# A change to a kernel

A Trainium2 kernel in Tile. Each change is traced through the code before it is run; then its result is given, and at the end why.

## The inputs

From the reference program:

~~~python
D_MODEL = 1024
BATCH = 1
SEQ = 1024
DEPTH = 1
HEAD_DIM = 64
A_Q_HEADS = 8
A_KV_HEADS = 2
A_WIDTH = A_Q_HEADS * HEAD_DIM
A_KV_WIDTH = A_KV_HEADS * HEAD_DIM
WINDOW = 128
BLOCK = 128
B_WIDTH = 256
B_BLOCKS = 4
B_BLOCK_DIM = B_WIDTH // B_BLOCKS
CONV_WIDTH = 4
LRU_C = 8.0
C_HEADS = 4
C_WIDTH = C_HEADS * HEAD_DIM
DECAY_RANK = 32
AICL_RANK = 32
VRES_RANK = 16
C_SHIFT_WIDTH = 3 * C_WIDTH + DECAY_RANK + AICL_RANK
GN_EPS = 64e-5
D_MIX = A_WIDTH + B_WIDTH + C_WIDTH
SPLIT_SIZES = (A_WIDTH, A_KV_WIDTH, A_KV_WIDTH, A_WIDTH,
               B_WIDTH, B_WIDTH,
               C_SHIFT_WIDTH, C_WIDTH)
D_IN = sum(SPLIT_SIZES)
LN_EPS = 1e-5
ALPHA = (2 * DEPTH) ** 0.25
BETA = (8 * DEPTH) ** -0.25
kernel_name = "hybrid_swa_rglru_rwkv7_deepnorm"
_first_inputs = setup_inputs
_narrow_inputs = setup_inputs
~~~

The reference program's inputs, by name, type and shape:

~~~text
x: float32 [1, 1024, 1024]
w_in: float32 [1, 1024, 2880]
w_out: float32 [1, 1024, 1024]
ln_g: float32 [1, 1024]
ln_b: float32 [1, 1024]
attn_sinks: float32 [1, 8]
conv_w: float32 [1, 4, 256]
conv_b: float32 [1, 256]
lru_wa: float32 [1, 4, 64, 64]
lru_ba: float32 [1, 256]
lru_wx: float32 [1, 4, 64, 64]
lru_bx: float32 [1, 256]
lru_lambda: float32 [1, 256]
rwkv_mu: float32 [1, 832]
rwkv_w0: float32 [1, 256]
rwkv_w2: float32 [1, 32, 256]
rwkv_a0: float32 [1, 256]
rwkv_a2: float32 [1, 32, 256]
rwkv_kk: float32 [1, 256]
rwkv_ka: float32 [1, 256]
rwkv_rk: float32 [1, 4, 64]
rwkv_gn_w: float32 [1, 256]
rwkv_gn_b: float32 [1, 256]
rwkv_v0: float32 [0, 256]
rwkv_v1: float32 [0, 256, 16]
rwkv_v2: float32 [0, 16, 256]
~~~

## The kernel

This version passes the check below. Parts that the changes do not touch are left out, as marked.

~~~python
import math
from contextlib import ExitStack
import numpy as np
import concourse.bass as bass
import concourse.tile as tile
from concourse import mybir
from concourse._compat import with_exitstack
F32 = mybir.dt.float32
F32R = mybir.dt.float32r
AF = mybir.ActivationFunctionType
ALU = mybir.AluOpType
AX = mybir.AxisListType
PSUM = bass.MemoryType.PSUM
DRAM = bass.MemoryType.DRAM
NOSYNC = mybir.DependencyInfo(mybir.DependencyClass.NoSync, mybir.DependencyReason.DATA)
D = 1024
SEQ = 1024
T = 512
NK = 8
CH = 64
NC = T // CH
HD = 64
GN_EPS = 64e-5
LN_EPS = 1e-5
ALPHA = 2.0 ** 0.25
CW = 0.5 * math.exp(-0.5)
NEG = -1.0e30
INV = 2
XSB = 7
PVN = 2
C0 = (1, 4, 3, 0, 6, 2, 5)
MM0 = (1, 5, 0, 6, 2, 3, 4)
EV0 = (1, 6, 2, 0, 5, 4, 3)
COPY_V = frozenset((
    "ax101 ax110 bt010 lx00 lx10 pt000 pt003 pt031 pt032 pt101 pt103 pt112 pt131 sb0 sb1 ss10 ss11 u01 "
    "ua0 ub0 va00 vb00 vk0 vt0 vt1 xb10 xb11 "
).split())
YL = (0,)
WARM = 4
PI = 4
PC = 3
NS = 3
NGATE = 2
AHEAD = (5, 2)
LISTED = (
    ["av", "xb0", "gb0", "ak", "xb1", "ga0", "q0", "ga2", "q1", "q2", "ga1", "gb1", "ga3", "q3",
     "gc0+gc1"],
    ["k1", "r1", "xb0", "av", "v0", "v1", "r0", "gb0", "ak", "q1", "q0", "gb1", "xb1", "ga0", "ga1",
     "q2", "q3", "ga3", "ga2", "gc0+gc1"],
)
PSB = (3, 2, 3)
MERGED = (
    "rsrrrrrrrrrrrrrrrrdrrrssrrrssssssssddddrdddcdrddddrdddldrddddrdddlllllldrddddrdddadrdddddrddlddrdddd"
    "rddddrddddrddaaababcbbcddrddddrrrrrdddrdddrdddrdaaababcbbddrdddrdddraaababdddrdddrddccbbcdrdddrdddrd"
    "llllllddrdddrdddrdddrdddrddaaababcbbcdrdddrdddrdddrdddrdddrdddrrrrrrrrsdddddrrrrrddddddddddddddddldd"
    "ddddddcddddddddddddddddddddddddrrrrrrrrrrrrssrrrssssssssoddddrddddrllllllddddrddddraddddrddddrddddrd"
    "dddraaadbabacbabababdddrddddrddddrddddrllldlllloodddrddddrccbbddddrrrrrdddrdcddrdddrdddraaababcbbddd"
    "rdddrddaaabaoobdrdddrdddrdddrdddrdddrccbbcoodddrdddrddrrrrrrrrrrrrrooooooooo"
)
ISSUED = {}
C_TILES = ["wa", "k0", "k1", "r0", "r1", "v0", "v1"]
B_TILES = ["xb0", "xb1", "gb0", "gb1"]
A_TILES = ["ak", "av", "q0", "ga0", "q1", "ga1", "q2", "ga2", "q3", "ga3"]
TILES = C_TILES + B_TILES + A_TILES + ["gc0", "gc1"]
PAR = {}
_n = 0
for _name, _w in (("mu", 7), ("w0", 2), ("a0", 2), ("kk", 2), ("ka", 2), ("rk", 2),
                  ("gnw", 2), ("gnb", 2), ("cw", 8), ("cb", 2), ("bab", 4),
                  ("lam", 2), ("sink", 8)):
    PAR[_name] = slice(_n, _n + _w)
    _n += _w
NPAR = _n
CON = {}
_n = 0
for _name, _w in (("ident", 128),
                  ("smask", 128), ("prev", 128), ("pmask", 256)):
    CON[_name] = slice(_n, _n + _w)
    _n += _w
NCON = _n
def merge(streams, flags):
    needs = {q: next(g) for q, g in streams.items()}
    for q in MERGED:
        w = needs[q]
        assert w is None or (w in flags if isinstance(w, str) else w()), (q, w)
        needs[q] = next(streams[q], "end")
    assert all(w == "end" for w in needs.values())
class Listed:
    def __init__(self, engine):
        self.engine, self.ins = engine, []
    def __getattr__(self, op):
        def call(*args, **kw):
            self.ins.append(getattr(self.engine, op)(*args, **kw).ins)
        return call
@with_exitstack
def hybrid_kernel(ctx: ExitStack, tc: tile.TileContext, xT, x, w_c, w_t, w_o,
                  par_d, con_d, w2_d, lng_d, lnb_d, out):
    nc = tc.nc
    TE, V, A, P, SQ = (Listed(q) for q in (nc.tensor, nc.vector, nc.scalar, nc.gpsimd, nc.sync))
    flags, cnt = set(), {}
    def on(name):
        return V
    def copy(name, out, src):
        if name in COPY_V:
            V.tensor_copy(out, src)
        else:
            A.copy(out, src)
    def count(name, d=1):
        cnt[name] = cnt.get(name, 0) + d
    def got(name):
        return cnt.get(name, 0)
    def after(n):
        mark = got("dense")
        return lambda: got("dense") >= mark + n or "dense" in flags
    pers = ctx.enter_context(tc.tile_pool(name="pers", bufs=1))
    psum = ctx.enter_context(tc.tile_pool(name="psum", bufs=2, space=PSUM))
    dram = ctx.enter_context(tc.tile_pool(name="dram", bufs=2, space=DRAM))
    PB = dict(zip(("pj", "rw", "g"), PSB))
    def pt(tag, name):
        return psum.tile([128, 512], F32, tag=tag, name=name, bufs=PB[tag])
    def s(pool, tag, shape, bufs, dt=F32, name=None):
        return pool.tile(shape, dt, tag=tag, name=name or tag, bufs=bufs)
    def xh(h, k, which):
        return s(pers, "x", [128, T], 16, F32R, f"x{which}_{h}_{k}")
    def wtile(name):
        return s(pers, "w", [128, 2, 4, 128], 4, F32R, name)
    def raw(shape, name):
        return s(pers, "raw", shape, 4, F32, name)
    def split(src, hi, lo, he, le):
        if he is A:
            A.copy(hi, src)
        else:
            he.tensor_copy(hi, src)
        le.tensor_sub(lo, src, hi.bitcast(F32))
    def mm_wa(ps, w, bh, bl, start, stop):
        if not stop:
            TE.matmul(ps, w, bh, start=start, stop=False)
        TE.matmul(ps[0:64], w[:, 0:64], bl, start=False, stop=False)
        if stop:
            TE.matmul(ps, w, bh, start=False, stop=True)
    def mm3(ps, ah, al, bh, bl, start, stop):
        TE.matmul(ps, ah, bh, start=start, stop=False)
        TE.matmul(ps, ah, bl, start=False, stop=False)
        TE.matmul(ps, al, bh, start=False, stop=stop)
    con = s(pers, "con", [128, NCON], 1)
    par = s(pers, "par", [128, NPAR], 1)
    C = {k: con[:, v] for k, v in CON.items()}
    PR = {k: par[:, v] for k, v in PAR.items()}
    ident = C["ident"]
    XH = [[None] * NK for _ in range(2)]
    XL = [[None] * NK for _ in range(2)]
    def load_x(h, k, he, le, ring):
        r = ring([128, T], f"xr_{h}_{k}")
        SQ.dma_start(r, xT[k * 128:(k + 1) * 128, h * T:(h + 1) * T])
        XH[h][k] = xh(h, k, "h")
        XL[h][k] = xh(h, k, "l")
        split(r, XH[h][k], XL[h][k], he, le)
    start_ps = {i: pt(tg, f"c0_{i}") for i, tg in zip(
        C0, [q for q in ("rw", "g", "pj") for _ in range(PB[q])])}
    st = ctx.enter_context(ExitStack())
    first = st.enter_context(tc.tile_pool(name="first", bufs=1))
    def raw1(shape, name):
        return s(first, "raw1", shape, 12, F32, name)
    def wtile1(shape, name):
        return s(first, "w1", shape, 8, F32R, name)
    hsum = s(pers, "hsum", [128, 128], 1, F32R)
    warm = s(first, "warm", [128, 256], 1)
    V.memset(warm, 0.0)
# ... lines 168 to 171 left out
    for _ in range(WARM):
        TE.matmul(start_ps[6][:, 0:256], warm[:, 0:128], warm, start=True, stop=True)
    P.tensor_copy(hsum, blocks)
    w2s = s(pers, "w2s", [128, 2, 512], 1, F32R)
    w2r = s(first, "w2r", [128, 512], 1)
    for k in range(NK):
# ... lines 178 to 180 left out
        hb, lb = wtile1([128, 384], f"wcbh_{k}"), wtile1([128, 256], f"wcbl_{k}")
        cuts = [slice(0, 128), slice(128, 512)] if k == 0 else [slice(0, 512)]
        load_x(0, k, V, V, raw1)
        for q in cuts:
# ... lines 185 to 202 left out
    st.close()
    dv = s(pers, "dv", [128, 64], 1)
    _o = [0]
    def dcol(w):
        a = dv[:, _o[0]:_o[0] + w]
        _o[0] += w
        return a
    omm, w0h, a0h = dcol(7), dcol(2), dcol(2)
    fs, fb = (dcol(2), dcol(2)), (dcol(2), dcol(2))
# ... lines 212 to 216 left out
    for hd in range(2):
        rs = slice(64 * hd, 64 * hd + 64)
        V.tensor_scalar_mul(fs[hd][rs], PR["kk"][rs], -0.5)
        V.tensor_scalar_mul(fb[hd][rs], PR["kk"][rs], -0.5)
# ... lines 221 to 223 left out
    V.memset(neg, NEG)
    sc = s(pers, "sc", [128, 16], 1)
    nl, al_, e1, t1, t2 = (sc[:, 2 * i:2 * i + 2] for i in range(5))
    ec = s(pers, "ec", [128, 4], 1)
    V.memset(ec[:, 0:2], math.e)
    V.memset(ec[:, 2:4], -0.5)
# ... lines 230 to 240 left out
    V.scalar_tensor_tensor(e1, e1, 2.0, t1, op0=ALU.add, op1=ALU.mult)
    V.tensor_scalar_max(nl, nl, 0.0)
    V.tensor_add(e1, e1, nl)
    V.tensor_scalar_mul(sp4, e1, 4.0)
    V.tensor_scalar_mul(nsp4, e1, -4.0)
    one5 = s(pers, "one5", [128, 2], 1)
    V.memset(one5[:, 0:1], 1.5)
    V.memset(one5[:, 1:2], GN_EPS)
    carry = s(pers, "carry", [128, 8], 1)
    xbc = s(pers, "xbc", [128, 2, 4], 1)
    hlast = s(pers, "hlast", [128, 2], 1)
    V.memset(carry, 0.0)
    V.memset(hlast, 0.0)
    KH = s(pers, "KH", [128, 2, T + 128], 1, F32R)
    KL = s(pers, "KL", [128, 2, T + 128], 1, F32R)
    vtok = s(pers, "vtok", [128, 5, 128], 1)
    YT = [[None] * 8 for _ in range(2)]
    def ytile(h, e):
        YT[h][e] = s(pers, "y", [128, T], 16, F32, f"y_{h}_{e}")
        return YT[h][e]
    wk = ctx.enter_context(tc.tile_pool(name="work", bufs=1, reuse_waits="tile"))
    def wt(tag, shape=(128, T), bufs=1, dt=F32, name=None):
        return s(wk, tag, list(shape), bufs, dt, name)
    GT = {}
    def evac_gate(name, h, ps):
        g = wt("gate", bufs=2, name=f"G_{name}_{h}")
        A.activation(g, ps, AF.Tanh, scale=0.5)
        V.scalar_tensor_tensor(g, g, 1.0, ps, op0=ALU.add, op1=ALU.mult)
        GT[name] = g
    XS = {}
    def evac_c(i, h, ps):
        name = C_TILES[i]
        mu, om, cr = PR["mu"][:, i:i + 1], omm[:, i:i + 1], carry[:, i:i + 1]
        xs = wt("xs", (128, T), XSB, name=f"xs_{name}_{h}")
        if name == "wa":
            t = rt(f"wa_{h}")[0:64]
            A.copy(t, ps[64:128])
            V.tensor_add(t, ps[0:64], t)
            ps, mu, om, cr, xs = t, mu[0:64], om[0:64], cr[0:64], xs[0:64]
        V.tensor_copy(xs[:, 0:1], cr)
        A.activation(xs[:, 1:T], ps[:, 0:T - 1], AF.Copy, scale=mu)
        if h == 0:
            V.tensor_mul(cr, ps[:, T - 1:T], mu)
        V.scalar_tensor_tensor(xs, ps, om, xs, op0=ALU.mult, op1=ALU.add)
        XS[name] = xs
        flags.add(f"{name}_{h}")
    def rt(name, shape=(128, T)):
        return wt("rt", shape, 6, F32, name)
    def head_sum(ps, hi, lo):
        TE.matmul(ps, hsum, hi, start=True, stop=False)
        TE.matmul(ps, hsum, lo, start=False, stop=True)
    def rwkv_prep(h, R):
        xwa = XS["wa"]
        A.activation(xwa[0:32], xwa[0:32], AF.Tanh)
        xs = wt("lt", (128, T + 3), 4, F32R, f"xsp_{h}")[:, 0:T]
        for o in (0, 32):
            A.copy(xs[2 * o:2 * o + 32], xwa[o:o + 32])
            V.tensor_sub(xs[2 * o + 32:2 * o + 64], xwa[o:o + 32], xs[2 * o:2 * o + 32].bitcast(F32))
        def lowrank(p):
            zps = pt("rw", f"z_{h}_{p}"), pt("rw", f"a_{h}_{p}")
            for q in range(2):
                for o, ps in enumerate(zps):
                    rs = slice(64 * o, 64 * o + 64)
                    TE.matmul(ps, w2s[rs, q, p * 128:p * 128 + 128], xs[rs], start=q == 0, stop=q == 1)
            tz = rt(f"tz_{h}_{p}")
            A.activation(tz, zps[0], AF.Tanh, bias=w0h[:, p:p + 1], scale=0.5)
            ta = rt(f"ta_{h}_{p}")
            A.activation(ta, zps[1], AF.Tanh, bias=a0h[:, p:p + 1], scale=0.5)
            return tz, ta
        dS = dram.tile([2, 2, T], F32, tag="dS", name=f"dS_{h}", bufs=2)
        dd = wt("dd", (128, 32), 2, name=f"dd_{h}")
        wc = wt("wc", (128, 16), 2, name=f"wc_{h}")
        R["wc"], R["dd"] = wc, dd
        for p in range(2):
            yield f"k{p}_{h}"
            sq = rt(f"sq_{h}_{p}")
            A.activation(sq, XS[f"k{p}"], AF.Square, scale=PR["kk"][:, p:p + 1])
            sqh = wt("rt", (128, T), 6, F32R, f"sqh_{h}_{p}")
            sql = wt("rt", (128, T), 6, F32R, f"sql_{h}_{p}")
            A.activation(sqh, XS[f"k{p}"], AF.Square, scale=PR["kk"][:, p:p + 1])
            on(f"sq{h}{p}").tensor_sub(sql, sq, sqh.bitcast(F32))
            yield None
            sp = pt("rw", f"ss_{h}_{p}")
            head_sum(sp, sqh, sql)
            copy(f"ss{h}{p}", sq, sp)
            SQ.dma_start(dS[:, p], sq[::64])
# ... lines 327 to 331 left out
        for p in range(2):
# ... lines 333 to 335 left out
            V.tensor_scalar_add(tz, tz, 1.0)
            rst = rt(f"rst_{h}_{p}")
            P.memset(rst, 1.0)
            P.memset(rst[:, ::CH], 0.0)
            cum = rt(f"cum_{h}_{p}")
            V.tensor_tensor_scan(cum, rst, tz, 0.0, op0=ALU.mult, op1=ALU.add)
            W = rt(f"W_{h}_{p}", (128, NC, CH + 1))
# ... lines 343 to 345 left out
            A.activation(cum, cum, AF.Exp, scale=CW)
            V.tensor_copy(wc[:, p * 8:p * 8 + 8].unsqueeze(2), W[:, :, CH:CH + 1])
            AR = wt("AR", (128, NC, 2, CH), 2, name=f"AR_{h}_{p}")
            if p == 0:
                R["BK"] = wt("BKUV", (128, NC, 2, 2, CH), 1, name=f"BK_{h}")
            BK = R["BK"]
            k3 = k.rearrange("p (c t) -> p c t", t=CH)
            yield None
            on(f"ck{h}{p}").tensor_mul(cum, cum, k)
            V.scalar_tensor_tensor(AR[:, :, 0, :], k3, PR["kk"][:, p:p + 1], W[:, :, 0:CH],
                                   op0=ALU.mult, op1=ALU.mult)
            f1 = rt(f"f1_{h}_{p}")
            A.activation(f1, ta, AF.Identity, bias=fb[0][:, p:p + 1], scale=fs[0][:, p:p + 1])
            A.activation(ta, ta, AF.Identity, bias=fb[1][:, p:p + 1], scale=fs[1][:, p:p + 1])
            yield f"r{p}_{h}"
            r = XS[f"r{p}"]
            on(f"ar{h}{p}").tensor_mul(AR[:, :, 1, :], r.rearrange("p (c t) -> p c t", t=CH), W[:, :, 1:CH + 1])
            f13, f23 = (t.rearrange("p (c t) -> p c t", t=CH) for t in (f1, ta))
            V.tensor_mul(BK[:, :, p, 0, :], cum3, f13)
            V.tensor_mul(BK[:, :, p, 1, :], cum3, f23)
            yield None
            V.scalar_tensor_tensor(r, r, PR["rk"][:, p:p + 1], k, op0=ALU.mult, op1=ALU.mult)
            E = on(f"rk{h}{p}")
            E.tensor_mul(r[0:64], r[0:64], ta[0:64])
            E.tensor_mul(r[64:128], r[64:128], f1[64:128])
            R[p] = dict(AR=AR, rk=r)
            flags.add(f"prep_{h}_{p}")
    def rwkv_bonus(h, R):
        for p in range(2):
            yield f"prep_{h}_{p}"
            rk = R[p]["rk"]
            rkh = wt("rt", (128, T), 6, F32R, f"rkh_{h}_{p}")
            rkl = wt("rt", (128, T), 6, F32R, f"rkl_{h}_{p}")
            split(rk, rkh, rkl, A, on(f"bo{h}{p}"))
            yield f"v{p}_{h}"
            bp = pt("rw", f"bo_{h}_{p}")
            head_sum(bp, rkh, rkl)
            y = ytile(h, 6 + p)
            V.tensor_mul(y, bp, XS[f"v{p}"])
            R[p]["y"] = y
            count("bonus")
    def rwkv_scores(h, R):
        X = wt("X", (128, 2, NC, 2, CH), 1, name=f"X_{h}")
        R["X"] = X
        mk = C["smask"]
        mA, mR = (mk[:, q:q + 64].unsqueeze(1).broadcast_to([128, 4, 64]) for q in (0, 64))
        for p in range(2):
            AR, BK = R[p]["AR"], R["BK"]
            R[p]["M"] = []
            for cg in range(2):
                yield f"prep_{h}_{p}" if p + cg < 2 else lambda: got("bonus") > 2 * h
                m = wt("xs", (128, 4, 2, CH), XSB, name=f"M_{h}_{p}_{cg}")
                R[p]["M"].append(m)
                cs = slice(4 * cg, 4 * cg + 4)
                for hd in range(2):
                    if hd:
                        yield None
                    rs = slice(64 * hd, 64 * hd + 64)
                    sp = pt("rw", f"sc_{h}_{p}_{cg}_{hd}")
                    sp3 = sp.rearrange("p (c t) -> p c t", t=128)
                    for c4 in range(4):
                        c = 4 * cg + c4
                        rhs = AR[rs, c]
                        TE.matmul(sp3[:, c4], BK[rs, c, p], rhs, start=True, stop=True)
                    V.tensor_mul(X[:, p, cs, hd], sp3[:, :, 0:64], mA)
                    V.tensor_mul(m[:, :, hd], sp3[:, :, 64:128], mR)
        flags.add(f"sc_{h}")
    def rwkv_inverse(h, R):
        X, dd = R["X"], R["dd"]
        dN = dram.tile([64, 32, 32], F32, tag="dN", name=f"dN_{h}", bufs=2)
        dNv = dN.rearrange("(h z b) s t -> h b s z t", h=2, b=2)
        for hd in range(2):
            for b in range(2):
                r0 = 64 * hd + 32 * b
                SQ.dma_start(dNv[hd, b], X.rearrange("q p c h t -> q (p c) h t")
                                  [r0:r0 + 32, :, hd, 32 * b:32 * b + 32])
        G = wt("G", (128, 32, 32), name=f"G_{h}")
        for q in range(2):
            SQ.dma_start(G[64 * q:64 * q + 64], dN)
        W = rt(f"TW_{h}", (128, 32, 16))
        Wf = W.rearrange("p a b -> p (a b)")
        P.memset(W, 0.0)
        P.memset(Wf[0:64, ::33], 1.0)
        P.memset(Wf[64:128, 16::33], 1.0)
        yield None
        V.tensor_mul(G, G, dd.unsqueeze(2).broadcast_to([128, 32, 32]))
        for sI in range(31):
            n, m = 31 - sI, sI // 2 + 1
            tmp = wt("u0", (128, 136), 2, name=f"it_{h}_{sI}")[:, 0:n * m].rearrange("p (a b) -> p a b", b=m)
            V.tensor_mul(tmp, G[:, sI, sI + 1:32].unsqueeze(2).broadcast_to([128, n, m]),
                         W[:, sI, 0:m].unsqueeze(1).broadcast_to([128, n, m]))
            V.tensor_add(W[:, sI + 1:32, 0:m], W[:, sI + 1:32, 0:m], tmp)
            if sI % INV == INV - 1:
                yield after(PI)
        V.tensor_mul(G[:, 0:16], W.rearrange("p a b -> p b a"), dd.unsqueeze(1).broadcast_to([128, 16, 32]))
        V.tensor_mul(W, W, dd.unsqueeze(2).broadcast_to([128, 32, 16]))
        dT = dram.tile([64, 32, 2, 16], F32, tag="dT", name=f"dT_{h}", bufs=2)
        dTt = dram.tile([64, 16, 2, 32], F32, tag="dTt", name=f"dTt_{h}", bufs=2)
        for q in range(2):
            SQ.dma_start(dT[:, :, q], W[64 * q:64 * q + 64])
        for q in range(2):
            SQ.dma_start(dTt[:, :, q], G[64 * q:64 * q + 64, 0:16])
        R["dT"], R["dTt"] = dT, dTt
    def rwkv_merge(h, R):
        yield f"v_{h}"
        X = R["X"]
# ... lines 452 to 455 left out
        Tt3, T113 = (z.rearrange("q p c t -> q (p c) t") for z in (Tt, T11))
        vt = R["dTt"].rearrange("(h z b) j q t -> h b (j q) z t", h=2, b=2)
        v11 = R["dT"].rearrange("(h z b) s q j -> h b s z (q j)", h=2, b=2)
        for hd in range(2):
            SQ.dma_start(T113[64 * hd:64 * hd + 32], v11[hd, 0])
        for b in (1, 0):
            for hd in range(2):
                r0 = 64 * hd + 32 * b
                SQ.dma_start(Tt3[r0:r0 + 32, :, 32 * b:32 * b + 32], vt[hd, b])
        yield None
        gp = pt("rw", f"gp_{h}")
        g4 = gp.rearrange("q (p c t) -> q p c t", p=2, c=NC)
        Gp = rt(f"Gp_{h}", (128, 2, NC, 32))
        tp = pt("rw", f"tp_{h}")
        t4 = tp.rearrange("q (p c t) -> q p c t", p=2, c=NC)
        for p in range(2):
            for c in range(NC):
                for hd in range(2):
                    a0, a1 = slice(64 * hd, 64 * hd + 32), slice(64 * hd + 32, 64 * hd + 64)
                    TE.matmul(g4[a1, p, c], X[a0, p, c, hd, 32:64], T11[a0, p, c],
                              start=True, stop=True, tile_position=(64 * hd, 64 * hd + 32))
        gv = gp.rearrange("q (z r j) -> q z j r", r=2, j=16)
        Gv = Gp.rearrange("q p c t -> q (p c t)").rearrange("q (z j r) -> q z j r", r=2, j=16)
# ... lines 479 to 481 left out
        for p in range(2):
            for c in range(NC):
                for hd in range(2):
                    a0, a1 = slice(64 * hd, 64 * hd + 32), slice(64 * hd + 32, 64 * hd + 64)
                    TE.matmul(t4[a0, p, c], Gp[a1, p, c], Tt[a1, p, c, 32:64],
                              start=True, stop=True, tile_position=(64 * hd + 32, 64 * hd))
        A.copy(Tt[0:32, :, :, 32:64], t4[0:32])
        V.tensor_copy(Tt[64:96, :, :, 32:64], t4[64:96])
        R["Tt"] = Tt
        flags.add(f"T_{h}")
        for p in range(2):
            for hd, rs in enumerate(HS):
                copy(f"ax{h}{p}{hd}", X[rs, p, :, hd], R[p]["AR"][rs, :, 0])
    def rwkv_tokmajor(h, R):
        for p in range(2):
            BK = R["BK"]
            BKt = wt("BKt", (128, NC, 2, CH), 2, name=f"BKt_{h}_{p}")
            for cg in range(2):
                yield f"prep_{h}_{p}"
                bp = pt("rw", f"bt_{h}_{p}_{cg}")
                for c4 in range(4):
                    TE.transpose(bp[:, 128 * c4:128 * c4 + 128], BK[:, 4 * cg + c4, p], ident)
                copy(f"bt{h}{p}{cg}", BKt[:, 4 * cg:4 * cg + 4], bp.rearrange("p (c h k) -> p c h k", c=4, h=2))
            R[p]["BKt"] = BKt
    def rwkv_v(h, R):
        for p in range(2):
            yield f"sc_{h}"
            v = XS[f"v{p}"]
            if p == 0:
                R["UV"] = wt("BKUV", (128, NC, 2, 2, CH), 1, name=f"UV_{h}")
            UV = R["UV"]
            vp = pt("rw", f"vp_{h}_{p}")
            for n in range(4):
                TE.transpose(vp[:, n * 128:n * 128 + 128], v[:, n * 128:n * 128 + 128], ident)
            v4 = vp.rearrange("q (n h k) -> q n h k", n=4, h=2)
            ms = wt("ms", (128, 4, 2), 2, name=f"ms_{h}_{p}")
            V.tensor_reduce(ms, v4, axis=AX.X, op=ALU.add)
            for e, src in enumerate(HS):
                for hd in range(2):
                    V.scalar_tensor_tensor(UV[HS[1 - hd], e::2, p, hd], ms[src, :, hd:hd + 1].broadcast_to([64, 4, CH]),
                                           -1.0 / HD, v4[src, :, hd], op0=ALU.mult, op1=ALU.add)
        flags.add(f"v_{h}")
    ST = [None]
    HS = [slice(0, 64), slice(64, 128)]
    def rwkv_chain(h, R):
        yield f"v_{h}"
        Tt, X, wc, UV = R["Tt"], R["X"], R["wc"], R["UV"]
        Yf = wt("G", (128, 2, T), 1, name=f"Yf_{h}")
        R["Yf"] = Yf
        def put_state(c):
            copy(f"sa{h}", UV[0:64, c, :, 0], ST[0][0:64])
            copy(f"sb{h}", UV[64:128, c, :, 1], ST[0][64:128])
        if h:
            put_state(0)
        else:
            P.memset(UV[0:64, 0, :, 0], 0.0)
            P.memset(UV[64:128, 0, :, 1], 0.0)
        for c in range(NC):
            first = h == 0 and c == 0
            last = h == 1 and c == NC - 1
            S = ST[0]
            if c:
                yield after(PC)
            ch = pt("rw", f"ch_{h}_{c}").rearrange("q (s p t) -> q s p t", s=4, p=2)
            yp = pt("rw", f"yp_{h}_{c}").rearrange("q (s p t) -> q s p t", s=4, p=2)[:, 0]
            for p in range(2):
                for hd, rs in enumerate(HS):
                    TE.matmul(ch[rs, 0, p], X[:, p, c, hd], UV[:, c, p, hd], start=True, stop=True)
            u0 = wt("u0", (128, 2, CH), 2, name=f"u0_{h}_{c}")
            copy(f"u0{h}", u0, ch[:, 0])
            if not first:
                for p in range(2):
                    for hd, rs in enumerate(HS):
                        TE.matmul(yp[rs, p], S[rs, p], R[p]["AR"][rs, c, 1], start=p == 0, stop=False)
            yield after(PC)
            for p in range(2):
                for hd, rs in enumerate(HS):
                    TE.matmul(ch[rs, 1, p], Tt[rs, p, c], u0[rs, p], start=True, stop=True)
            copy(f"ua{h}", UV[0:64, c, :, 0], ch[0:64, 1])
            copy(f"ub{h}", UV[64:128, c, :, 1], ch[64:128, 1])
            yield after(PC)
            if not last:
                for p in range(2):
                    for hd, rs in enumerate(HS):
                        TE.matmul(ch[rs, 2, p], R[p]["BKt"][:, c, hd], UV[:, c, p, hd], start=True, stop=True)
                Sn = wt("S", (128, 2, CH), 2, name=f"S_{h}_{c}")
                wb = wc.rearrange("q (p c) -> q p c", p=2)[:, :, c:c + 1].broadcast_to([128, 2, CH])
                if first:
                    V.tensor_mul(Sn, ch[:, 2], wb)
                else:
                    V.tensor_add(Sn, ch[:, 2], S)
                    V.tensor_mul(Sn, Sn, wb)
                ST[0] = Sn
                if c + 1 < NC:
                    put_state(c + 1)
            for p in range(2):
                for hd, rs in enumerate(HS):
                    TE.matmul(yp[rs, p], UV[:, c, p, hd], R[p]["M"][c // 4][:, c % 4, hd],
                              start=first and p == 0, stop=p == 1)
            copy(f"yf{h}", Yf[:, :, c * CH:(c + 1) * CH], yp)
        flags.add(f"y_{h}")
# ... lines 583 to 608 left out
    XB = {}
    def lt(name):
        return wt("lt", (128, T + 3), 4, F32, name)
    def evac_xb(p, h, ps):
        cw = [PR["cw"][:, 2 * j + p:2 * j + p + 1] for j in range(4)]
        xc = lt(f"xc_{h}_{p}")[:, 0:T]
        A.activation(xc, ps, AF.Identity, scale=cw[3], bias=PR["cb"][:, p:p + 1])
        for d in (1, 2, 3):
            V.scalar_tensor_tensor(xc[:, d:], ps[:, 0:T - d], cw[3 - d], xc[:, d:], op0=ALU.mult, op1=ALU.add)
        if h == 0:
            past = s(pers, "past", [128, 3], 2, F32, f"past_{p}")
            V.tensor_copy(past, ps[:, T - 3:T])
            xn = xbc[:, p, 0:3]
# ... lines 622 to 628 left out
    def lru(h, p):
# ... lines 630 to 632 left out
        yield None
        xh, xl = (wt("lt", (128, T + 3), 4, F32R, f"{q}_{h}_{p}")[:, 0:T] for q in ("lxh", "lxl"))
        copy(f"lx{h}{p}", xh, xc)
        on(f"ll{h}{p}").tensor_sub(xl, xc, xh.bitcast(F32))
        ps = [pt("g", f"lg_{h}_{p}_{b}") for b in range(2)]
        cs = slice(256 + 128 * p, 384 + 128 * p)
        for n, (w, xx) in enumerate(((0, xh), (0, xl), (1, xh))):
            for b, rs in enumerate(HS):
                TE.matmul(ps[b], w2s[rs, w, cs], xx[rs], start=n == 0, stop=n == 2)
        yield None
        tr, ti = (lt(f"{q}_{h}_{p}")[:, 0:T] for q in ("tr", "ti"))
        for b, rs in enumerate(HS):
            for o, t in enumerate((tr, ti)):
                q = HS[o]
                A.activation(t[rs], ps[b][q], AF.Tanh, bias=bab[q, 2 * p + b:2 * p + b + 1], scale=0.5)
        a, a2 = lt(f"a_{h}_{p}")[:, 0:T], xc
        A.activation(a, tr, AF.Exp, scale=nsp4[:, p:p + 1], bias=nsp4[:, p:p + 1])
        A.activation(tr, tr, AF.Tanh, scale=sp4[:, p:p + 1], bias=sp4[:, p:p + 1])
        yield None
        V.scalar_tensor_tensor(ti, ti, 1.0, xc, op0=ALU.add, op1=ALU.mult)
        A.activation(a2, a, AF.Square)
        V.scalar_tensor_tensor(a2, a2, 1.0, tr, op0=ALU.add, op1=ALU.mult)
        yield None
        A.activation(a2, a2, AF.Sqrt)
        V.scalar_tensor_tensor(ti, ti, 0.5, a2, op0=ALU.mult, op1=ALU.mult)
        yield None
        V.tensor_tensor_scan(tr, a, ti, 0.0 if h == 0 else hlast[:, p:p + 1], op0=ALU.mult, op1=ALU.add)
        if h == 0:
            V.tensor_copy(hlast[:, p:p + 1], tr[:, T - 1:T])
        V.scalar_tensor_tensor(ytile(h, 4 + p), tr, 0.5, GT[f"gb{p}"], op0=ALU.mult, op1=ALU.mult)
        count("gate_used")
        count("lru")
    Q = {}
    NS = 3
    def evac_k(h, ps):
        if h == 1:
            V.tensor_copy(KH[:, :, 0:128], KH[:, :, T:T + 128])
            V.tensor_copy(KL[:, :, 0:128], KL[:, :, T:T + 128])
        for j, rs in enumerate(HS):
            A.copy(KH[rs, j, 128:], ps[rs])
        for j, rs in enumerate(HS):
            V.tensor_sub(KL[rs, j, 128:], ps[rs], KH[rs, j, 128:].bitcast(F32))
            for z in (KH, KL):
                A.copy(z[HS[1 - j], j, 128:], z[rs, j, 128:].bitcast(F32))
    VT = [None]
    def evac_v(h, ps):
        VT[0] = wt("PT", (128, T), 4, name=f"vt_{h}")
        copy(f"vt{h}", VT[0], ps)
        count("vt")
    def v_tokens(h):
        tp = pt("g", f"vtp_{h}")
        for n in range(4):
            TE.transpose(tp[:, n * 128:(n + 1) * 128], VT[0][:, n * 128:(n + 1) * 128], ident)
        if h == 1:
            V.tensor_copy(vtok[:, 0], vtok[:, 4])
        copy(f"vk{h}", vtok[:, 1:5], tp.rearrange("p (n d) -> p n d", d=128))
    def evac_q(g, h, ps):
        q = wt("q", (128, 2, T), 2, F32R, f"q{g}_{h}")
        for j, rs in enumerate(HS):
            A.activation(q[rs, j], ps[rs], AF.Copy, scale=0.125)
        for j, rs in enumerate(HS):
            V.scalar_tensor_tensor(q[HS[1 - j], j], ps[rs], 0.125, q[rs, j].bitcast(F32),
                                   op0=ALU.mult, op1=ALU.subtract)
        Q[g] = q
    PV, AQ, BQ = {}, [], []
    prevm = C["prev"].bitcast(mybir.dt.uint32).unsqueeze(1).broadcast_to([128, 2, 128])
    def scores_stream():
        for h in range(2):
            yield f"ak_{h}"
            for g in range(4):
                for n in range(4):
                    yield lambda: f"q{g}_{h}" in flags and len(AQ) - got("tp") < NS
                    q = Q[g]
                    w0 = 128 if h + n == 0 else 0
                    st = wt("s", (128, 2, 129), NS, name=f"s_{h}_{g}_{n}")
                    mn = wt("mn", (128, 4), 4, name=f"mn_{h}_{g}_{n}")
                    sp = pt("g", f"sp_{h}_{g}_{n}").rearrange("p (j k) -> p j k", j=2)
                    qs, ks = slice(n * 128, n * 128 + 128), slice(n * 128 + w0, n * 128 + 256)
                    for j, rs in enumerate(HS):
                        TE.matmul(sp[:, j, w0:256], q[:, j, qs], KH[:, j, ks], start=True, stop=False)
                        TE.matmul(sp[:, j, w0:256], q[:, j, qs], KL[:, j, ks], start=False, stop=True)
                    past = neg.unsqueeze(2).broadcast_to([128, 2, 128]) if w0 else sp[:, :, 0:128]
                    V.copy_predicated(sp[:, :, 128:256], prevm, past)
                    V.tensor_copy(sp[:, :, 127:128], PR["sink"][:, g::4].unsqueeze(2))
                    V.tensor_reduce(mn[:, 0:2], sp[:, :, 127:256], axis=AX.X, op=ALU.max, negate=True)
                    for j in range(2):
                        A.activation(st[:, j], sp[:, j, 127:256], AF.Exp, bias=mn[:, j:j + 1],
                                     accum_out=mn[:, 2 + j:3 + j])
                    V.reciprocal(mn[:, 2:4], mn[:, 2:4])
                    for j in range(2):
                        A.activation(st[:, j, 1:129], st[:, j, 1:129], AF.Copy, scale=mn[:, 2 + j:3 + j])
                    AQ.append((h, g, n, st, w0 // 128))
                    if n == 3:
                        count("q_used")
            flags.add(f"scores_{h}")
    def turn_stream():
        for i in range(32):
            yield lambda: len(AQ) > i and len(BQ) - got("pv") + got("vt") < 4
            h, g, n, st, b0 = AQ[i]
            tp = pt("g", f"tp_{h}_{g}_{n}")[:, 0:256].rearrange("p (j t) -> p j t", j=2)
            for j in range(2):
                TE.transpose(tp[:, j], st[:, j, 1:129], ident)
            PT = wt("PT", (128, 2, 2, 128), 4, name=f"PT_{h}_{g}_{n}")
            if b0:
                copy(f"pt{h}{g}{n}", PT[:, 1], tp)
            else:
                V.tensor_mul(PT, tp.unsqueeze(1).broadcast_to([128, 2, 2, 128]),
                             C["pmask"].rearrange("p (b t) -> p b t", b=2).unsqueeze(2)
                             .broadcast_to([128, 2, 2, 128]))
            BQ.append((h, g, n, PT, b0))
            count("tp")
    def pv_stream():
        for i in range(0, 32, PVN):
            if i % 16 == 0:
                yield f"av_{i // 16}"
                v_tokens(i // 16)
                count("vt", -1)
            yield lambda: len(BQ) >= i + PVN and (i % 4 + PVN < 4 or f"ga{i // 4 % 4}_{i // 16}" in flags)
            for h, g, n, PT, b0 in BQ[i:i + PVN]:
                if n == 0:
                    PV[g] = pt("g", f"pv_{h}_{g}")
                pv = PV[g]
                for b in range(b0, 2):
                    for j in range(2):
                        rs = slice(64 * j, 64 * j + 64)
                        TE.matmul(pv[rs, n * 128:(n + 1) * 128], vtok[:, n + b, rs], PT[:, b, j],
                                  start=b == b0, stop=b == 1)
                count("pv")
            if n == 3:
                V.scalar_tensor_tensor(ytile(h, g), pv, 0.5, GT[f"ga{g}"], op0=ALU.mult, op1=ALU.mult)
                count("gate_used")
            if i + PVN == 16:
                flags.add("pv_0")
    groups = []
    for hh in range(2):
        if hh:
            groups.append((1, C_TILES[0:2], True))
        groups.extend((hh, nms.split("+"), False) for nms in LISTED[hh])
    units = []
# ... lines 772 to 777 left out
    WO = {}
    where = {q: i for i, q in enumerate(units)}
    done = {"load": 0, "split": 0}
    RAW, WS, KEPT = {}, {}, {}
    def kept(q):
        return q[0] == "w" and q[1] == 1 and ("w", 0, *q[2:]) in where
    def ahead(u):
        while done["load"] < min(len(units), u + AHEAD[0]):
            q = units[done["load"]]
            if kept(q):
                pass
            elif q[0] == "w":
                _, h, n, kh = q
                RAW[q] = raw([128, 4, 128], f"wr_{n}_{h}_{kh}")
                SQ.dma_start(RAW[q], w_t[TILES.index(n), :, 4 * kh:4 * kh + 4, :])
            else:
                _, h, k = q
                RAW[q] = raw([128, T], f"xr_{h}_{k}")
                SQ.dma_start(RAW[q], xT[k * 128:(k + 1) * 128, h * T:(h + 1) * T])
            done["load"] += 1
        while done["split"] < min(len(units), u + AHEAD[1]):
            q = units[done["split"]]
            if q[0] == "w":
# ... lines 801 to 809 left out
                else:
                    split(RAW[q], *WS[q], A, on(f"w{n}{h}{kh}"))
                    if h == 0:
                        KEPT[n, kh] = dram.tile([128, 2, 4, 128], F32, tag=f"kept_{n}_{kh}",
# ... lines 814 to 820 left out
    def evac(nm, h, ps):
        if nm in C_TILES:
            evac_c(C_TILES.index(nm), h, ps)
        elif nm[0] == "g":
            evac_gate(nm, h, ps)
        elif nm[0] == "x":
            evac_xb(int(nm[2]), h, ps)
        elif nm[0] == "q":
            evac_q(int(nm[1]), h, ps)
        else:
            (evac_k if nm == "ak" else evac_v)(h, ps)
        flags.add(f"{nm}_{h}")
    def room(h, nms):
        nm = nms[0]
        if nm[0] == "g":
            return got("gate") + len(nms) - got("gate_used") <= NGATE
        if nm[0] == "q":
            return got("q") - got("q_used") < 2
        if nm[0] == "x":
            return got("xb") - got("lru") < 1
        if h and nm in ("ak", "av"):
            return ("scores_0" if nm == "ak" else "pv_0") in flags
        if h and nm in ("r0", "r1", "v0", "v1"):
            return "y_0" in flags
        return True
    def dense_stream():
        for h, nms, with_x in groups:
            ahead(where["w", h, nms[0], 0])
            yield lambda: room(h, nms)
            if nms[0][0] in "gqx":
                count({"g": "gate", "q": "q", "x": "xb"}[nms[0][0]], len(nms))
            pss = [pt("pj", f"pj_{n}_{h}") for n in nms]
            for k in range(NK):
                if k:
                    yield None
                kh, k4 = divmod(k, 4)
                for n, ps in zip(nms, pss):
                    ahead(where["w", h, n, kh])
                    if with_x:
                        ahead(where["x", h, k])
                    (mm_wa if n == "wa" else mm3)(ps, *(w[:, k4] for w in WS["w", h, n, kh]),
                                                  XH[h][k], XL[h][k], k == 0, k == NK - 1)
                count("dense")
            for n, ps in zip(nms, pss):
                evac(n, h, ps)
        flags.add("dense")
    def wout_stream():
        def bonus():
            return "v_1" in flags and got("bonus") == 4
        chain = "y_1"
        free = [("xs", bonus), ("lt", lambda: got("lru") == 4), ("lt", None),
                ("q", "scores_1"), ("q", None), ("PT", lambda: got("pv") == 32), ("PT", None),
                ("AR", chain), ("AR", None), ("Tt", None), ("xs", None), ("xs", None), ("BKUV", None),
                ("rt", "out_1"), ("rt", None), ("rt", None)]
        bufs = {"xs": XSB, "lt": 4, "q": 2, "PT": 4, "AR": 2, "rt": 6}
        for i, (tag, when) in enumerate(free):
            e, j = order[i // 2], i % 2
            yield when
            names = f"woh_{e}_{j}", f"wol_{e}_{j}"
            if tag in ("G", "q", "AR", "Tt", "BKUV"):
                both = wt(tag, (128, 2, T), bufs.get(tag, 1), F32R, f"wo_{e}_{j}")
                hi, lo = both[:, 0], both[:, 1]
            else:
                hi, lo = (wt(tag, (128, T), bufs[tag], F32R, nm) for nm in names)
            r = raw([128, T], f"wor_{e}_{j}")
            SQ.dma_start(r, w_o[e, :, j * T:(j + 1) * T])
            split(r, hi, lo, A, V)
            WO[e, j] = hi, lo
    def rwkv_stream(side):
        for h in range(2):
            if side:
                yield lambda: h in RS
                R = RS[h]
                yield from rwkv_bonus(h, R)
                yield from rwkv_tokmajor(h, R)
                yield from rwkv_v(h, R)
            else:
                yield f"wa_{h}"
                R = RS[h] = {}
# ... lines 900 to 905 left out
    def lru_stream():
        for h in range(2):
            for p in range(2):
                yield from lru(h, p)
    RS = {}
    for i in EV0:
        evac_c(i, 0, start_ps[i])
    merge({"r": rwkv_stream(False), "s": rwkv_stream(True), "a": scores_stream(),
           "b": turn_stream(), "c": pv_stream(), "l": lru_stream(), "o": wout_stream(), "d": dense_stream()}, flags)
    YS = {}
    def split_y(h, e):
        yh = s(pers, "x", [128, T], 16, F32R, f"yh_{h}_{e}")
        yl = s(pers, "x", [128, T], 16, F32R, f"yl_{h}_{e}")
        split(YT[h][e], yh, yl, A, YL[e % len(YL)] and V or P)
        YS[h, e] = (yh, yl)
    def mmo(ps, h, e, i, js, ei):
        tsl = slice(i * 128, (i + 1) * 128)
        yh, yl = YS[h, e]
        j, c = divmod(js.start, T)
        hi, lo = WO[e, j]
        cs = slice(c, c + js.stop - js.start)
        mm3(ps, yh[:, tsl], yl[:, tsl], hi[:, cs], lo[:, cs], ei == 0, ei == 7)
    def load_res(h, i):
        t0 = h * T + i * 128
        tag, bufs = (("BKt", 2), ("BKt", 2), ("G", 1))[(4 * h + i) % 3]
        xr = wt(tag, (128, D), bufs, F32, f"xres_{h}_{i}")
        SQ.dma_start(xr, x[t0:t0 + 128, :])
        return xr
    halves = [slice(0, T), slice(T, D)]
    quarters = [slice(q, q + T // 2) for q in range(0, D, T // 2)]
    def evac_o(st, n, xr, js, ps):
        V.scalar_tensor_tensor(xr[:, js], xr[:, js], ALPHA, ps, op0=ALU.mult, op1=ALU.add)
        V.bn_stats(st[:, n], xr[:, js])
    def finish(h, i, xr, st):
        t0 = h * T + i * 128
        mv = s(pers, "mv", [128, 4], 2, F32, f"mv_{h}_{i}")
        V.bn_aggr(mv[:, 0:2], st)
        V.tensor_scalar_add(mv[:, 2:3], mv[:, 1:2], LN_EPS)
        P.tensor_tensor(mv[:, 3:4], mv[:, 2:3], mhalf, op=ALU.pow)
        for js in halves:
            V.scalar_tensor_tensor(xr[:, js], xr[:, js], mv[:, 0:1], lng[:, js], op0=ALU.subtract, op1=ALU.mult)
        for js in quarters if (h, i) == (1, 3) else halves:
            V.scalar_tensor_tensor(xr[:, js], xr[:, js], mv[:, 3:4], lnb[:, js], op0=ALU.mult, op1=ALU.add)
            SQ.dma_start(out[t0:t0 + 128, js], xr[:, js])
# ... lines 950 to 979 left out
    for name, engine in (("tensor", TE), ("vector", V), ("scalar", A), ("gpsimd", P), ("sync", SQ)):
# ... lines 981 to 987 left out
        for a, b in zip(seq, seq[1:]):
            tc.add_manual_dep(b, a.name, NOSYNC, reason="order of the engine")
# ... lines 990 to 996 left out
    c0 = 1792
# ... lines 998 to 1015 left out
def _constants():
    f = np.float32
    i = np.arange(128)
    c = {"ident": np.eye(128, dtype=f)}
    sI, t = (i % 64)[:, None], np.arange(64)[None, :]
    c["smask"] = np.concatenate([sI < t, sI <= t], 1).astype(f)
    c["prev"] = (i[:, None] < i[None, :]).astype(f)
    c["pmask"] = np.concatenate([i[:, None] > i[None, :], i[:, None] <= i[None, :]], 1).astype(f)
    return c
# ... lines 1025 to 1038 left out
    two = lambda a: np.asarray(a).reshape(2, 128).T
# ... lines 1040 to 1055 left out
_ARGS = ["xT", "x", "w_c", "w_t", "w_o", "par", "con", "w2", "lng", "lnb"]
def kernel(**inputs):
# ... lines 1058 to 1063 left out
    for name in _ARGS:
        a = np.ascontiguousarray(packed[name])
        arrays[f"in_{name}"] = a
        args.append(nc.dram_tensor(f"in_{name}", a.shape, mybir.dt.from_np(a.dtype), kind="ExternalInput").ap())
    args.append(nc.dram_tensor("out_0", (SEQ, D), F32, kind="ExternalOutput").ap())
# ... lines 1069 to 1073 left out
~~~

## The check

Each version is built for the chip and then run in the instruction-level simulator with its race detector on. The run must end, and the outputs must be finite and agree with the reference within bounds. A version can fail by a data race, a semaphore race, a deadlock, NaN or inf, wrong values, a read of memory that it has not written, or a refusal by the build. The simulator fills memory that was never written with NaN and refuses most reads of bytes that still belong to an earlier tile. Tile gives a tile its slot at its first write; tiles of one tag take their slots in the order in which the code first writes them, while other ready work may be reordered; a deadlock over slots is found when the kernel is built.

## Change 1, to the kernel above

~~~diff
--- before.py
+++ after.py
@@ -261,6 +261,7 @@
     wk = ctx.enter_context(tc.tile_pool(name="work", bufs=1, reuse_waits="tile"))
     def wt(tag, shape=(128, T), bufs=1, dt=F32, name=None):
         return s(wk, tag, list(shape), bufs, dt, name)
+    HS = [slice(0, 64), slice(64, 128)]
     GT = {}
     def evac_gate(name, h, ps):
         g = wt("gate", bufs=2, name=f"G_{name}_{h}")
@@ -388,7 +389,7 @@
         X = wt("X", (128, 2, NC, 2, CH), 1, name=f"X_{h}")
         R["X"] = X
         mk = C["smask"]
-        mA, mR = (mk[:, q:q + 64].unsqueeze(1).broadcast_to([128, 4, 64]) for q in (0, 64))
+        mA, mR = (mk[:, q:q + 64].unsqueeze(1).unsqueeze(1).broadcast_to([128, 2, 2, 64]) for q in (0, 64))
         for p in range(2):
             AR, BK = R[p]["AR"], R["BK"]
             R[p]["M"] = []
@@ -396,19 +397,16 @@
                 yield f"prep_{h}_{p}" if p + cg < 2 else lambda: got("bonus") > 2 * h
                 m = wt("xs", (128, 4, 2, CH), XSB, name=f"M_{h}_{p}_{cg}")
                 R[p]["M"].append(m)
-                cs = slice(4 * cg, 4 * cg + 4)
-                for hd in range(2):
-                    if hd:
+                for c2 in range(2):
+                    if c2:
                         yield None
-                    rs = slice(64 * hd, 64 * hd + 64)
-                    sp = pt("rw", f"sc_{h}_{p}_{cg}_{hd}")
-                    sp3 = sp.rearrange("p (c t) -> p c t", t=128)
-                    for c4 in range(4):
-                        c = 4 * cg + c4
-                        rhs = AR[rs, c]
-                        TE.matmul(sp3[:, c4], BK[rs, c, p], rhs, start=True, stop=True)
-                    V.tensor_mul(X[:, p, cs, hd], sp3[:, :, 0:64], mA)
-                    V.tensor_mul(m[:, :, hd], sp3[:, :, 64:128], mR)
+                    sp = pt("rw", f"sc_{h}_{p}_{cg}_{c2}").rearrange("p (c h t) -> p c h t", c=2, h=2)
+                    c0 = 4 * cg + 2 * c2
+                    for c in range(2):
+                        for hd, rs in enumerate(HS):
+                            TE.matmul(sp[:, c, hd], BK[rs, c0 + c, p], AR[rs, c0 + c], start=True, stop=True)
+                    V.tensor_mul(X[:, p, c0:c0 + 2], sp[:, :, :, 0:64], mA)
+                    V.tensor_mul(m[:, 2 * c2:2 * c2 + 2], sp[:, :, :, 64:128], mR)
         flags.add(f"sc_{h}")
     def rwkv_inverse(h, R):
         X, dd = R["X"], R["dd"]
@@ -522,7 +520,6 @@
                                            -1.0 / HD, v4[src, :, hd], op0=ALU.mult, op1=ALU.add)
         flags.add(f"v_{h}")
     ST = [None]
-    HS = [slice(0, 64), slice(64, 128)]
     def rwkv_chain(h, R):
         yield f"v_{h}"
         Tt, X, wc, UV = R["Tt"], R["X"], R["wc"], R["UV"]
~~~

### Trace

1. Hunks in order.
 - `HS = [slice(0, 64), slice(64, 128)]` moves up to just after `wt`; no buffer is touched.
 - `mA, mR` become `[128, 2, 2, 64]` broadcasts of `C["smask"]`.
 - The inner loop of `rwkv_scores` runs over chunk pairs `c2` instead of head halves `hd`. One PSUM tile of tag "rw" (`sc_{h}_{p}_{cg}_{c2}`, 2 KiB, one bank) now holds 2 chunks × 2 heads × 128 columns. It receives four matmuls that alternate `rs`. The two `tensor_mul` write `X[:, p, c0:c0 + 2]` and `m[:, 2 * c2:2 * c2 + 2]`.
 - The old `HS` line before `rwkv_chain` goes away.

2. Name `HS`. Python resolves it when each closure runs, and every stream is run by `merge`, after both the old and the new position. `rwkv_scores` reads `HS` at its first step, when the new assignment has been executed. The value is unchanged, so `HS[1 - hd]` in `rwkv_v` and `HS[1 - j]` in `evac_k` keep their meaning. The new local `c0` lies inside `rwkv_scores`, so the later `c0 = 1792` does not meet it.

3. Mask shapes. `mk[:, 0:64]` is `[128, 64]`; two `unsqueeze(1)` calls give `[128, 1, 1, 64]`, which broadcasts to `[128, 2, 2, 64]`. `X` is `(128, 2, NC, 2, CH)`, so `X[:, p, c0:c0 + 2]` is `[128, 2, 2, 64]`. `sp[:, :, :, 0:64]` is `[128, 2, 2, 64]`, and so is the `m` slice of `(128, 4, 2, CH)`. All four agree. The VectorE multiplies take one PSUM input and one SBUF input, which the Trainium skill's PSUM page permits (at most one tensor input from PSUM).

4. Are all elements of `X` and `M` still written before they are read? For p=0, cg=0, c2=0: c0=0, giving chunks 0 and 1, both heads. At c2=1: c0=2, giving chunks 2 and 3. For the middle trip p=0, cg=1, c2=0: c0=4. For the last, p=1, cg=1, c2=1: c0=6, giving chunks 6 and 7 and `m[:, 2:4]`. Coverage is 8 chunks × 2 heads × 2 p, as before. `flags.add(f"sc_{h}")` still follows the last trip, and the reader `R[p]["M"][c // 4][:, c % 4, hd]` finds chunk c at 4·cg + 2·c2 + c. Values and indices close.

5. Does the stream keep its step count for `MERGED`? The old loop made one `yield None` at hd=1 per (p, cg). The new one makes one at c2=1. Both take eight "rw" tiles per half with the same two consumers each, so the ring of `PSB[1]` = 2 banks turns over as before. `X` and `m` are first written in the same order, `X` then `m`. This gives no new slot cycle.

6. The matmuls themselves. `BK[rs, c0 + c, p]` is `[64, 2, 64]`, i.e. a 64 × 128 stationary operand, and `AR[rs, c0 + c]` is a 64 × 128 moving operand. The output `sp[:, c, hd]` covers all 128 partitions and 128 columns, which is 512 bytes at offset 1024·c + 512·hd. Each has K=64, starting at partition 0 for hd=0 and at partition 64 for hd=1. No `tile_position` is passed, and the TensorE page says that the row position must match where the operands start: row 0 for hd=0 and row 64 for hd=1. So hd=0 uses the row tile of rows 0-63 and hd=1 that of rows 64-127.

7. Which bank and quadrants do these write? For c2=0 the issue order is (c=0, hd=0) bytes 0-511, (0, 1) bytes 512-1023, (1, 0) bytes 1024-1535, (1, 1) bytes 1536-2047, all in one bank and all in quadrants 0 to 3. Columns are disjoint, so no value is overwritten. The question is whether two of these writes are in the bank at the same time.

8. The TensorE page says that matmuls whose operands lie in distinct row groups run concurrently, with starts about 4 ns apart. In-order start and completion on that queue does not separate them in time. (0,0) and (0,1) occupy rows 0-63 and 64-127, so neither holds the other's rows, and nothing printed lies between them. The PSUM page says different row tiles may not access one bank at the same time and that software must synchronise them. It gives error 1004 as measured for two TensorE writes of different row tiles into one bank × quadrant.

9. Does Tile insert an order? Both instructions are on TensorE, and within one PSUM tile two TensorE instructions get queue order only, which does not cover writes from different row tiles. Any manual dependencies between consecutive `seq` entries are `NOSYNC`, which would fix issue order and add no semaphore wait. No line closes the suspicion.

10. Was this pairing present before? In the old loop each `sp` held one `hd`, so all four matmuls of a bank came from one row tile; the next `hd` took a new tile. `lowrank` uses `zps[0]` for rows 0-63 and `zps[1]` for rows 64-127, and `lru` uses `ps[b]` per row tile. `rwkv_chain` writes `ch[rs, 1, p]` from `Tt[rs, p, c]`: two row tiles in one bank, but hd=0 writes quadrants 0-1 and hd=1 quadrants 2-3. `g4` and `t4` in `rwkv_merge` also split by quadrant. The changed scores alone put two row tiles in the same bank and the same quadrants.

11. Do the `start=True` flags harm data? Each clears bits of the bank, and no later matmul accumulates there, since every group is one matmul with `stop=True`. A clear removes bits and leaves data alone, so earlier columns stay. This closes as to values.

12. Weighing: names, shapes, coverage, slot order and flags close. What remains is the adjacent hd=0 and hd=1 writes to one bank and all its quadrants with no wait between them. They occur from the first trip (h=0, p=0, cg=0, c2=0) and in every later one, since the code puts no wait or drain between the two. The forecast is a PSUM bank conflict between two TensorE writes, reported as a race.

Verdict before the run: it fails with a data race (chance of passing: 5 in 100).

### Result

The version failed with a data race.

~~~text
PsumBankConflict: PSUM bank conflict (core 0): PE WRITE(sc_0_0_0_0_625) and the earlier PE WRITE(sc_0_0_0_0_625) both use PSUM bank 1, partitions 0-31, and nothing orders them: the earlier instruction is PE instruction #259 and engine PE is only synchronized with PE instructions through #226. PSUM collision: two Tensor Engine matmuls from different row tiles (stationary operands at SBUF partitions 0 and 64, tiling mode 64x128) write the same PSUM bank quadrant (partitions 0-127 and 0-127) without ordering. The PE array runs different row tiles of one tiling mode concurrently; on trn2 this is NRT error 1004 (PSUM_COLLISION) at 4 or more fp32 columns per matmul and silently wrong sums at 1-2 columns.
Prior Instruction I-626 :  PE Matmult wait:S[Activation_49]>=51 out=[dt.float32@sc_0_0_0_0_625_set:[[512, 128], [1, 128]]] in=[dt.float32@AR_0_0_577_set:[[1024, 64], [1, 128]], dt.float32@BK_0_578_set:[[2048, 64], [1, 128]]] start_tensor_calc=True stop_tensor_calc=True tile_size=(64, 128) tile_position=(0, 0) 
Current Instruction I-627 :  PE Matmult out=[dt.float32@sc_0_0_0_0_625_set+128:[[512, 128], [1, 128]]] in=[dt.float32@AR_0_0_577_set+65536:[[1024, 64], [1, 128]], dt.float32@BK_0_578_set+131072:[[2048, 64], [1, 128]]] start_tensor_calc=True stop_tensor_calc=True tile_size=(64, 128) tile_position=(64, 0) 
~~~

## Trying a fix

Steps 8 and 9 found it: I-626 is (c=0, hd=0) at tile_position (0, 0), I-627 is (c=0, hd=1) at (64, 0), +128 columns, same bank 1; the four-matmul loop alternating `rs` set it off. A cross-engine wait must separate the heads.

~~~diff
--- before.py
+++ after.py
@@ -403,6 +403,8 @@
                     sp = pt("rw", f"sc_{h}_{p}_{cg}_{c2}").rearrange("p (c h t) -> p c h t", c=2, h=2)
                     c0 = 4 * cg + 2 * c2
-                    for c in range(2):
-                        for hd, rs in enumerate(HS):
+                    for hd, rs in enumerate(HS):
+                        if hd:
+                            V.tensor_copy(sp[:, :, 1, 0:1], sp[:, :, 0, 0:1])
+                        for c in range(2):
                             TE.matmul(sp[:, c, hd], BK[rs, c0 + c, p], AR[rs, c0 + c], start=True, stop=True)
                     V.tensor_mul(X[:, p, c0:c0 + 2], sp[:, :, :, 0:64], mA)
~~~

The copy reads a column of both hd=0 outputs and writes one that each hd=1 matmul overwrites, so VectorE waits for the first row tile and TensorE for VectorE. With `start=True` the copied values vanish before the multiplies. Tiles, yields and the two-head multiplies stay. The new waits follow code order on both engines, so no cycle is expected. The remaining risk is an unseen fault behind the collision, or left-out lines that reorder the engines. Chance of passing: 88 in 100.

The patched version passed the check.

The pass confirms that the copy between the heads orders the two row tiles; the patched version was not run on a chip. It cures the fault and keeps the two-head tile and multiplies, and adds one copy per tile. "A cross-engine wait must separate the heads" is too strong: the first row tile's writes have to end before the second's begin only while both share a bank and quadrant, and the kernel before the change used one tile per head.

## Why change 1 failed

The PSUM page of the Trainium skill decides the case: different row tiles may not write one bank × quadrant at the same time, and software has to order them; disjoint columns do not help. Before the change each `sp` held one `hd`, so one row tile's four matmuls had the bank to themselves. A run on the chip would go wrong too: the page measured error 1004 at 4 or more fp32 columns, and each matmul here has 128.

The trace in hindsight. Steps 6 to 9 decided it, and they hold on the point of the fault: row tiles 0 and 64, one bank, all quadrants, no wait. Step 9's `NOSYNC` remark rested on a `seq` whose building is left out; the failing run confirms only that no order reached this pair. Step 10's "alone" passes over left-out lines, such as 583 to 608; the pass of the patched version shows no second fault, but does not prove the word for every line. The repeat of the pair on later trips, in step 12, was not seen, because the message names only the first trip.

To carry over. When matmuls from different row tiles of one tiling mode, such as K=64 operands at partitions 0 and 64, are regrouped into one PSUM tile, check whether their outputs share a bank and quadrant with no wait or explicit drain between them; disjoint columns and queue order do not separate different row tiles of one tiling mode.
